# A change to a kernel

A Trainium2 kernel in Tile. Each change is traced through the code before it is run; then its result is given, and at the end why.

## The inputs

From the reference program:

~~~python
D_MODEL = 1024
BATCH = 1
SEQ = 512
DEPTH = 2
HEAD_DIM = 64
BLOCK_Q = 128
ROPE_THETA = 10000.0
LN_EPS = 1e-5
N_SB_HEADS = D_MODEL // (2 * HEAD_DIM)
N_DSA_HEADS = D_MODEL // (2 * HEAD_DIM)
N_IDX_HEADS = 4
IDX_DIM = 64
DSA_TOPK_MAX = 256
N_DIFF_HEADS = D_MODEL // (2 * HEAD_DIM)
DIFF_DIM = HEAD_DIM
D_FF = ((-(-8 * D_MODEL // 3)) + 255) // 256 * 256
SB_W = N_SB_HEADS * HEAD_DIM
DSA_W = N_DSA_HEADS * HEAD_DIM
EVEN_SPLITS = (SB_W, SB_W, SB_W, DSA_W, HEAD_DIM, HEAD_DIM, N_IDX_HEADS * IDX_DIM, IDX_DIM, N_IDX_HEADS)
EVEN_IN = sum(EVEN_SPLITS)
EVEN_OUT = SB_W + DSA_W
DIFF_W = N_DIFF_HEADS * 2 * DIFF_DIM
N_EVEN = (DEPTH + 1) // 2
N_ODD = DEPTH // 2
ALPHA = (2 * DEPTH) ** 0.25
BETA = (8 * DEPTH) ** -0.25
kernel_name = 'hybrid_sb_dsa_diff_block'
F32 = jnp.float32
_drawn_inputs = setup_inputs
def setup_inputs(seed: int = 0) -> dict:
    key = jax.random.key(seed)
    ks = jax.random.split(key, 24)
    def nrm(i, shape, scale):
        return jax.random.normal(ks[i], shape, F32) * scale
    return {
        'x': nrm(0, (BATCH, SEQ, D_MODEL), 1.0),
        'c': nrm(1, (BATCH, D_MODEL), 1.0),
        'positions': jnp.broadcast_to(jnp.arange(SEQ, dtype=jnp.int32), (BATCH, SEQ)),
        'w_mod': nrm(2, (DEPTH, D_MODEL, 6 * D_MODEL), 0.1 * D_MODEL ** -0.5),
        'b_mod': nrm(3, (DEPTH, 6 * D_MODEL), 0.01),
        'w_in_even': nrm(4, (N_EVEN, D_MODEL, EVEN_IN), D_MODEL ** -0.5),
        'w_out_even': nrm(5, (N_EVEN, EVEN_OUT, D_MODEL), BETA * EVEN_OUT ** -0.5),
        'w_in_odd': nrm(6, (N_ODD, D_MODEL, 3 * DIFF_W), D_MODEL ** -0.5),
        'lam_q1': nrm(7, (N_ODD, DIFF_DIM), 0.1),
        'lam_k1': nrm(8, (N_ODD, DIFF_DIM), 0.1),
        'lam_q2': nrm(9, (N_ODD, DIFF_DIM), 0.1),
        'lam_k2': nrm(10, (N_ODD, DIFF_DIM), 0.1),
        'subln_g': 1.0 + nrm(11, (N_ODD, 2 * DIFF_DIM), 0.02),
        'w_out_odd': nrm(12, (N_ODD, DIFF_W, D_MODEL), BETA * DIFF_W ** -0.5),
        'ln_mix_g': 1.0 + nrm(13, (DEPTH, D_MODEL), 0.02),
        'ln_mix_b': nrm(14, (DEPTH, D_MODEL), 0.02),
        'w_gate': nrm(15, (DEPTH, D_MODEL, D_FF), D_MODEL ** -0.5),
        'w_up': nrm(16, (DEPTH, D_MODEL, D_FF), D_MODEL ** -0.5),
        'w_down': nrm(17, (DEPTH, D_FF, D_MODEL), BETA * D_FF ** -0.5),
        'ln_ffn_g': 1.0 + nrm(18, (DEPTH, D_MODEL), 0.02),
        'ln_ffn_b': nrm(19, (DEPTH, D_MODEL), 0.02),
    }
def setup_inputs(seed=0):
    import zlib
    import numpy as np
    out = dict(_drawn_inputs(seed))
    spreads = {}
    factors = {'b_mod': 3.051,
     'lam_q1': 33.536,
     'lam_k1': 52.408,
     'lam_q2': 26.441,
     'lam_k2': 41.327,
     'subln_g': 23.43}
    for name, (base, spread) in spreads.items():
        noise = np.random.default_rng([zlib.crc32(name.encode()), seed]).standard_normal(out[name].shape)
        drawn = base * np.exp(spread * noise) if base else spread * noise
        out[name] = jnp.asarray(drawn.astype(out[name].dtype))
    for name, factor in factors.items():
        out[name] = (out[name] * factor).astype(out[name].dtype)
    return out
~~~

## The kernel

This version passes the check below. Parts that the changes do not touch are left out, as marked.

~~~python
import math
from contextlib import ExitStack
import concourse.bass as bass
import concourse.tile as tile
from concourse import mybir
from concourse._compat import with_exitstack
F32 = mybir.dt.float32
F32R = mybir.dt.float32r
I32 = mybir.dt.int32
AF = mybir.ActivationFunctionType
OP = mybir.AluOpType
AX = mybir.AxisListType
PSUM = bass.MemoryType.PSUM
P = 128
S = 512
D = 1024
KT = D // P
FF = 2816
EPS = 1e-5
ALPHA = 4.0 ** 0.25
NEG = -1e30
TAKEN = -3e38
TAP = None
LAMBDA_INIT = 0.8 - 0.6 * math.exp(-0.3)
TURN_AT = 5
SEGS = [(0, 6), (6, 6), (12, 6), (18, 4)]
HALVES = [(0, 256), (256, 256)]
TWO_PI_A = 6.28125
TWO_PI_B = 0.0019350051879882812
TWO_PI_C = 3.019916050561733e-07
ROUND = 12582912.0
@with_exitstack
def hybrid_kernel(ctx, tc, x, c, positions, w_mod, b_mod, w_in_even, w_out_even, w_in_odd,
                  lam_q1, lam_k1, lam_q2, lam_k2, subln_g, w_out_odd, ln_mix_g, ln_mix_b,
                  w_gate, w_up, w_down, ln_ffn_g, ln_ffn_b, cst, out):
    nc = tc.nc
    pe, act, dve, pool, sp = nc.tensor, nc.scalar, nc.vector, nc.gpsimd, nc.sync
    cp = ctx.enter_context(tc.tile_pool(name="cp", bufs=1))
    sb = ctx.enter_context(tc.tile_pool(name="sb", bufs=1))
    ps = ctx.enter_context(tc.tile_pool(name="ps", bufs=1, space=PSUM))
    def T(tag, shape, dt, bufs, name=None):
        return sb.tile(shape, dt, tag=tag, name=name or tag, bufs=bufs)
    def acc(name="pp"):
        return ps.tile([P, S], F32, tag="pp", name=name, bufs=2)
    def bank(name="z"):
        return ps.tile([P, S], F32, tag="z", name=name, bufs=6)
    def wd(name, dt=F32):
        return T("wd", [P, S], dt, 5, name)
    def ab(name, dt=F32, n=1280):
        return T("ab", [P, 1280], dt, 5, name)[:, :n]
    def r1(name, dt=F32):
        return T("r1", [P, S], dt, 24, name)
    def raw(name="raw"):
        return T("raw", [P, 2048], F32, 2, name)
    ct = cp.tile([P, 2 * P + 2], F32, name="ct")
    sp.dma_start(ct, cst[:, :2 * P + 2])
    ident, swap = ct[:, 0:P], ct[:, P:2 * P]
    inv_col, sign_col = ct[:, 2 * P:2 * P + 1], ct[:, 2 * P + 1:2 * P + 2]
    vr2 = wd("vr2")
    act.dma_start(vr2[65:73, :P], c.rearrange("o (k p) -> (o k) p", p=P))
    for i, v in enumerate((ln_mix_g, ln_mix_b, ln_ffn_g, ln_ffn_b)):
        act.dma_start(vr2[16 * i:16 * i + 16, :P], v.rearrange("l (k p) -> (l k) p", p=P))
    act.dma_start(vr2[64:65, :P], subln_g)
    vr1 = wd("vr1")
    act.dma_start(vr1[:96, :P], b_mod.rearrange("l (k p) -> (l k) p", p=P))
    xa = [cp.tile([P, D], F32, name=f"xa{b}") for b in range(4)]
    for b in range(4):
        act.dma_start(xa[b], x[0, P * b:P * b + P, :])
    ct2 = wd("ct2")
    act.dma_start(ct2, cst[:, 2 * P + 2:6 * P + 2])
    pos_i = wd("pos_i", I32)
    act.dma_start(pos_i, bass.AP(tensor=positions.tensor, offset=positions.offset, ap=[[0, P], [1, S]]))
    lam_in = wd("lam_in")[:, :256].rearrange("p (a b) -> p a b", b=64)
    for i, v in enumerate((lam_q1, lam_k1, lam_q2, lam_k2)):
        act.dma_start(lam_in[:, i, :], bass.AP(tensor=v.tensor, offset=v.offset, ap=[[0, P], [1, 64]]))
    cst_r = cp.tile([P, 5, P], F32R, name="cst_r")
    ident_r, negtri_r, negones_r, bias_sb_r, bias_c_r = (cst_r[:, i, :] for i in range(5))
    bias_c = cp.tile([P, P], F32, name="bias_c")
    ones_m = cp.tile([P, P], F32, name="ones_m")
    dve.memset(ones_m, 1.0)
    mhalf = cp.tile([P, 32], F32, name="mhalf")
    dve.memset(mhalf, -0.5)
    cols1 = cp.tile([P, 96], F32, name="cols1")
    cols2 = cp.tile([P, 96], F32, name="cols2")
    pv = bank("pv")
    pe.transpose(pv[:, :73], vr2[:73, :P], ident[:73, :73])
    dve.tensor_copy(cols2[:, :73], pv[:, :73])
    sc_bc = cp.tile([P, KT, 32], F32, name="sc_bc")
    silu_c = cp.tile([P, KT], F32, name="silu_c")
    act.activation(silu_c, cols2[:, 65:73], AF.Silu)
    dve.tensor_copy(sc_bc, silu_c.unsqueeze(2).to_broadcast([P, KT, 32]))
    pv = bank("pv")
    pe.transpose(pv[:, :96], vr1[:96, :P], ident[:96, :96])
    dve.tensor_copy(cols1, pv[:, :96])
    dve.tensor_copy(ident_r, ident)
    dve.tensor_copy(cst_r[:, 1:5, :].rearrange("p a b -> p (a b)"), ct2)
    dve.tensor_copy(bias_c, ct2[:, 3 * P:4 * P])
    modc = cp.tile([P, 2, 48], F32, name="modc")
    def mod_cols(pm, n, dst, bias):
        s = wd("mods")[:, :n]
        dve.transpose(s, pm)
        dve.tensor_add(dst, s.rearrange("p (m e) -> p m e", e=32)[:, :, 0], bias)
    def quads(t):
        return t.rearrange("k (m q p) -> k q m p", q=4, p=32)
    def mod_start():
        pm = acc("pm")
        for k in range(KT):
            for i in range(2):
                t = ab("wm", n=D)
                sp.dma_start(t, w_mod[0, P * k:P * k + P, D * i:D * i + D])
                for q in range(4):
                    pe.matmul(pm[32 * q:32 * q + 32, 256 * i:256 * i + 256].rearrange("a (m p) -> a m p", p=32), lhsT=sc_bc[:, k, :],
                              rhs=quads(t)[:, q], start=(k == 0 and i == 0), stop=(k == KT - 1), skip_group_check=True)
        mod_cols(pm, S, modc[:, 0, 0:16], cols1[:, 0:16])
    def row_of(v, name):
        t = T("row", [P, D], F32, 2, name)
        sp.dma_start(t, bass.AP(tensor=v.tensor, offset=v.offset, ap=[[0, P], [1, D]]))
        return t
    rows = {}
    def mod_side(l, i):
        if i in (2, 5):
            rows[l, i] = row_of(b_mod[l, D * i:D * i + D], "grow")
        for h in range(2):
            c0 = D * i + S * h
            a = T("wm", [P, S], F32, 3, "macc")
            for k in range(KT):
                t = T("wm", [P, S], F32, 3, "wm")
                sp.dma_start(t, w_mod[l, P * k:P * k + P, c0:c0 + S])
                if k == 0:
                    dve.tensor_scalar(a, t, silu_c[:, 0:1], None, op0=OP.mult)
                else:
                    dve.scalar_tensor_tensor(a, t, silu_c[:, k:k + 1], a, op0=OP.mult, op1=OP.add)
                yield
            pm = acc("pm")
            if i in (2, 5):
                r = rows[l, i][:, S * h:S * h + S]
                pe.matmul(pm, lhsT=ones_m, rhs=a, start=True, stop=True)
                dve.scalar_tensor_tensor(r, pm, 1.0, r, op0=OP.add, op1=OP.add)
            else:
                for q in range(4):
                    pe.matmul(pm[32 * q:32 * q + 32, :P].rearrange("a (m p) -> a m p", p=32), lhsT=ones_m[:, :32], rhs=quads(a)[:, q],
                              start=True, stop=True, skip_group_check=True)
                j = 8 * i + 4 * h
                mod_cols(pm[:, :P], P, modc[:, l, j:j + 4], cols1[:, 48 * l + j:48 * l + j + 4])
    der = cp.tile([P, 18, KT], F32, name="der")
    def mcol(l, i):
        return modc[:, l, 8 * i:8 * i + 8]
    def plus1(j, col):
        dve.tensor_scalar(der[:, j, :], col, 1.0, None, op0=OP.add)
        return der[:, j, :]
    def drain(*gens):
        for g in gens:
            for _ in g:
                pass
    made, filling = set(), [None]
    def need(*tiles):
        while not all(id(t) in made for t in tiles):
            next(filling[0])
    def weave(main, fill, ratio):
        owed = 0.0
        filling[0] = fill
        for cost in main:
            owed += cost * ratio
            while owed > 0:
                got = next(fill, None)
                if got is None:
                    break
                owed -= got
    def chain(*gens):
        for g in gens:
            yield from g
    def beside(main, side, every):
        for i, cost in enumerate(main):
            if i % every == every - 1:
                next(side, None)
            yield cost
    def split_w(src, eng=None):
        n = src.shape[1] * src.shape[2]
        oh, ol = (T(t, [P, 1024], F32R, 4)[:, :n].rearrange("p (k m) -> p k m", m=src.shape[2]) for t in ("wh", "wl"))
        act.activation(oh, src, AF.Copy)
        (eng or dve).tensor_tensor(ol, src, oh, op=OP.subtract)
        return oh, ol
    def mm3(o, a, b, start, stop):
        (ah, al), (bh, bl) = a, b
        pe.matmul(o, lhsT=ah, rhs=bh, start=start, stop=False, skip_group_check=True)
        pe.matmul(o, lhsT=ah, rhs=bl, start=False, stop=False, skip_group_check=True)
        pe.matmul(o, lhsT=al, rhs=bh, start=False, stop=stop, skip_group_check=True)
    hh, hl = [None] * KT, [None] * KT
    def new_h():
        for m in range(KT):
            hh[m] = T("hh", [P, S], F32R, KT)
            hl[m] = T("hl", [P, S], F32R, KT)
    def hk(k, cs):
        return hh[k][:, cs], hl[k][:, cs]
    ALL = slice(0, S)
    def load_cols(w, c0, n):
        t = raw()[:, :KT * n].rearrange("p (k m) -> p k m", m=n)
        sp.dma_start(t, w[:, c0:c0 + n].rearrange("(k p) m -> p k m", p=P))
        return t
    def col_tiles(w, c0, uses):
        for i in range(0, len(uses), 2):
            t = load_cols(w, c0 + P * i, 2 * P)
            for j in range(2):
                yield t[:, :, P * j:P * j + P], uses[i + j]
    def dense(tiles):
        later = None
        for src, use in tiles:
            n = src.shape[-1]
            wh, wl = split_w(src)
            o = acc("po")
            for k in range(KT):
                mm3(o[:n], (wh[:, k, :], wl[:, k, :]), hk(k, ALL), k == 0, k == KT - 1)
                if k == 2 and later:
                    later()
                    later = None
                yield 0.65
            later = use(o)
        if later:
            later()
            yield 0.0
    turn_b = [None]
    def turn_last():
        if turn_b[0]:
            turn_b[0]()
            turn_b[0] = None
    def dense_first(tiles, halves):
        group = [(split_w(src), use, (acc if i < 2 else bank)("pf"), src.shape[-1]) for i, (src, use) in enumerate(tiles)]
        for c0, cn in halves:
            cs = slice(c0, c0 + cn)
            for k in range(KT):
                if k == TURN_AT:
                    turn_last()
                for (wh, wl), use, o, n in group:
                    mm3(o[:n, cs], (wh[:, k, :], wl[:, k, :]), hk(k, cs), k == 0, k == KT - 1)
                yield 0.65 * len(group) * cn / S
        for _, use, o, n in group:
            later = use(o)
            if later:
                later()
    def proj_tokens(w, c0, evac, parts=((0, 1, 2, 3),)):
        ws = []
        for kk in range(0, KT, 4):
            t = raw().rearrange("p (k m) -> p k m", m=S)
            sp.dma_start(t, w[P * kk:P * kk + 4 * P, c0:c0 + S].rearrange("(k p) m -> p k m", p=P))
            for k2 in range(0, 4, 2):
                wh, wl = split_w(t[:, k2:k2 + 2, :])
                ws += [(wh[:, j, :], wl[:, j, :]) for j in range(2)]
        for part in parts:
            os = [bank("pv") for _ in part]
            for k in range(KT):
                if k == TURN_AT:
                    turn_last()
                for b, o in zip(part, os):
                    bs = slice(P * b, P * b + P)
                    mm3(o, hk(k, bs), ws[k], k == 0, k == KT - 1)
                yield 0.65 * len(part)
            for b, o in zip(part, os):
                evac(b, o)
    cos_t = cp.tile([P, S], F32, name="cos_t")
    sin_t = cp.tile([P, S], F32, name="sin_t")
    def rope_tables():
        ang = wd("ang")
        dve.tensor_copy(ang, pos_i)
        dve.tensor_scalar(ang, ang, inv_col, None, op0=OP.mult)
        for t, turn, add in ((sin_t, 0.0, 0.0), (cos_t, 0.25, math.pi / 2)):
            n, r = wd("n"), wd("r")
            dve.tensor_scalar(n, ang, 1.0 / (2 * math.pi), turn, op0=OP.mult, op1=OP.add)
            dve.tensor_scalar(n, n, ROUND, None, op0=OP.add)
# ... lines 269 to 271 left out
            dve.scalar_tensor_tensor(r, n, -TWO_PI_C, r, op0=OP.mult, op1=OP.add)
            dve.tensor_scalar(r, r, add, None, op0=OP.add)
            dve.tensor_scalar(r, r, 3.1415925, -3.1415925, op0=OP.min, op1=OP.max)
            act.activation(t, r, AF.Sin)
        dve.tensor_scalar(sin_t, sin_t, sign_col, None, op0=OP.mult)
    def rope(dst, scale):
        def use(o):
            q = wd("rq")
            act.activation(q, o, AF.Copy, scale=scale)
            def later():
                rot = acc("rot")
                pe.matmul(rot, lhsT=swap, rhs=q, start=True, stop=True)
                t = wd("rt")
                dve.tensor_tensor(t, rot, sin_t, op=OP.mult)
                pool.tensor_tensor(q, q, cos_t, op=OP.mult)
                dve.tensor_tensor(dst, q, t, op=OP.add)
                made.add(id(dst))
            return later
        return use
    def keep(dst, scale=1.0):
        def use(o):
            act.activation(dst, o, AF.Copy, scale=scale)
            made.add(id(dst))
        return use
# ... lines 296 to 303 left out
    def ln_cols(i, g, b, sc, sh):
        G, B = der[:, 2 * i, :], der[:, 2 * i + 1, :]
        dve.scalar_tensor_tensor(G, sc, 1.0, g, op0=OP.add, op1=OP.mult)
        dve.scalar_tensor_tensor(B, sc, 1.0, b, op0=OP.add, op1=OP.mult)
        dve.tensor_tensor(B, B, sh, op=OP.add)
# ... lines 309 to 321 left out
        dve.tensor_scalar(xa[b], xa[b], r, nm, op0=OP.mult, op1=OP.add)
    def turn(bs, cols, g, bb):
        G, B = cols
        n = P * len(bs)
        cs = slice(P * bs[0], P * bs[0] + n)
        if bs[0] == 0:
            new_h()
        per = S // n
        for m0 in range(0, KT, per):
            t = bank("tx")
            for m in range(m0, m0 + per):
                for j, b in enumerate(bs):
                    pe.transpose(t[:, n * (m - m0) + P * j:n * (m - m0) + P * j + P], xa[b][:, P * m:P * m + P], ident)
            for m in range(m0, m0 + per):
                tm = t[:, n * (m - m0):n * (m - m0) + n]
                act.activation(hh[m][:, cs], tm, AF.Identity, scale=G[:, m:m + 1], bias=B[:, m:m + 1])
                h = wd("hf")[:, :n]
                dve.tensor_scalar(h, tm, G[:, m:m + 1], B[:, m:m + 1], op0=OP.mult, op1=OP.add)
                (pool if m % 2 else dve).tensor_tensor(hl[m][:, cs], h, hh[m][:, cs], op=OP.subtract)
        for b in bs:
            if b == 0:
                rows["g"], rows["b"] = row_of(g, "lng"), row_of(bb, "lnb")
            pool.tensor_tensor(xa[b], xa[b], rows["g"], op=OP.mult)
            pool.tensor_tensor(xa[b], xa[b], rows["b"], op=OP.add)
    def norm_to_h(cols, g, b):
        def after(blk, stage):
            if stage == 0:
                ln_block(blk)
            elif blk == 2:
                turn((0, 1), cols, g, b)
            elif blk == 3:
                turn_b[0] = lambda: turn((2, 3), cols, g, b)
        return after
    def rows_w(w, k0, nk, h):
        t = raw()[:, :nk * S].rearrange("p (k m) -> p k m", m=S)
        sp.dma_start(t, w[P * k0:P * k0 + P * nk, S * h:S * h + S].rearrange("(k p) m -> p k m", p=P))
        return t
    def down(w, k0, ops, grow, first):
        nk = len(ops)
        for h in range(2):
            os = [bank("pd") for _ in range(4)]
            for kk in range(0, nk, 2):
                if kk % 4 == 0:
                    t = rows_w(w, k0 + kk, min(4, nk - kk), h)
                wh, wl = split_w(t[:, kk % 4:kk % 4 + 2, :])
                for j in range(2):
                    for b in range(4):
                        bs = slice(P * b, P * b + P)
                        oh, ol = ops[kk + j]
                        mm3(os[b], (oh[:, bs], ol[:, bs]), (wh[:, j, :], wl[:, j, :]), kk + j == 0, kk + j == nk - 1)
                        yield 0.65
            for b in range(4):
                partial(os[b], b, h, grow, first)
    def down_last(w, k0, ops, grow, after):
        assert len(ops) == 4
        ws = {}
# ... lines 378 to 393 left out
    def ffn(l, grow, after):
        pend = None
        for si, (f0, nf) in enumerate(SEGS):
# ... lines 397 to 405 left out
            def gate_use(g):
                def use(o):
                    act.activation(g, o, AF.Silu)
                return use
            for f2 in range(f0, f0 + nf, 2):
                tg = load_cols(w_gate[l], P * f2, 256)
                tu = load_cols(w_up[l], P * f2, 256)
                tiles = []
                for j in range(2):
                    js = slice(P * j, P * j + P)
                    g = wd("sg")
                    tiles += [(tg[:, :, js], gate_use(g)), (tu[:, :, js], up_use(g))]
                if si == 0 and f2 == 0:
                    yield from dense_first(tiles, HALVES)
                else:
                    yield from dense(tiles)
            if pend:
                yield from down(w_down[l], *pend, grow(), si == 1)
            pend = (f0, ops)
        yield from down_last(w_down[l], *pend, grow(), after)
    mod_start()
    xt = [r1("xt") for _ in range(KT)]
    for m in range(KT):
        px = bank("px")
        for b in range(4):
            pe.transpose(px[:, P * b:P * b + P], xa[b][:, P * m:P * m + P], ident)
        (dve.tensor_copy if m % 2 else act.copy)(xt[m], px)
    new_h()
    scp = plus1(12, mcol(0, 1))
    for m in range(KT):
        s1, s2 = scp[:, m:m + 1], mcol(0, 0)[:, m:m + 1]
        act.activation(hh[m], xt[m], AF.Identity, scale=s1, bias=s2)
        dve.tensor_scalar(xt[m], xt[m], s1, s2, op0=OP.mult, op1=OP.add)
        (pool if m % 2 else dve).tensor_tensor(hl[m], xt[m], hh[m], op=OP.subtract)
    rope_tables()
    W = w_in_even[0]
    if TAP:
        TAP(nc,'modc0',modc[:,0,:16]); TAP(nc,'cos',cos_t); TAP(nc,'sin',sin_t)
        for m in range(KT): TAP(nc,f'h0_{m}',hh[m]); TAP(nc,f'l0_{m}',hl[m])
    kix, qix = r1("kix"), [r1("qix") for _ in range(2)]
    vd = cp.tile([P, 4, 68], F32, name="vd")
    vw = wd("vw")
    tk = raw()[:, :KT * P].rearrange("p (k m) -> p k m", m=P)
    for j in range(2):
        sp.dma_start(tk[:, :, 64 * j:64 * j + 64], W[:, 2432:2496].rearrange("(k p) m -> p k m", p=P))
    tq = load_cols(W, 2176, 256)
    tv = raw()[:, :KT * 68].rearrange("p (k m) -> p k m", m=68)
    sp.dma_start(tv[:, :, :64], W[:, 2112:2176].rearrange("(k p) m -> p k m", p=P))
    sp.dma_start(tv[:, :, 64:68], W[:, 2496:2500].rearrange("(k p) m -> p k m", p=P))
    def use_vw(o):
        act.activation(vw[:68, :], o[:68, :], AF.Copy)
    drain(dense_first([(tk, rope(kix, 1.0)), (tq[:, :, 0:P], rope(qix[0], 0.125)), (tq[:, :, P:256], rope(qix[1], 0.125)),
                       (tv, use_vw)], ((0, S),)))
    pv = bank("pv")
    for b in range(4):
        pe.transpose(pv[:, 68 * b:68 * b + 68], vw[:68, P * b:P * b + P], ident[:68, :68])
    dve.tensor_copy(vd.rearrange("p b m -> p (b m)"), pv[:, :272])
    wix = cp.tile([P, 4, 4], F32, name="wix")
    dve.tensor_scalar(wix, vd[:, :, 64:68], 0.5, None, op0=OP.mult)
    if TAP: TAP(nc,'kix',kix); TAP(nc,'qix0',qix[0]); TAP(nc,'vd',vd); TAP(nc,'wix',wix)
    maskb = {0: bias_c_r}
    scores = {}
    def index_scores():
        for i in range(3, 0, -1):
            n = P * (i + 1)
            sc = r1("score")[:, :n]
            scores[i] = sc
            dve.memset(sc[:, :P * i], 0.0)
# ... lines 474 to 497 left out
    oT = [None] * 8
    def put_o(hp, o):
        a, b = r1("o_h", F32R), r1("o_l", F32R)
        act.activation(a, o, AF.Copy)
        dve.tensor_tensor(b, o, a, op=OP.subtract)
        oT[hp] = (a, b)
    STRIP = ((0, 0, 0, 512), (1, 0, 512, 384), (2, 0, 1024, 256), (1, 384, 896, 128))
    SPAN = ((0, 0, 512), (1, 512, 1024), (2, 1024, 1280))
    def sb_heads(qk):
        Z, WT = {}, {}
        def scores_of(h):
            q, k = qk[h // 2]
            need(q, k)
            pb = 64 * (h % 2)
            z = Z[h] = [bank("za"), bank("zb"), bank("zc")]
            for s, (i, f, _, n) in enumerate(STRIP):
                pe.matmul(z[i][:, f:f + n], lhsT=k[pb:pb + 64, P * s:P * s + P], rhs=q[pb:pb + 64, P * s:S],
                          start=(f == 0), stop=False, skip_group_check=True)
                pe.matmul(z[i][:, f:f + P], lhsT=ident_r, rhs=bias_sb_r, start=False, stop=True, skip_group_check=True)
            l, hi, lo = ab("l"), ab("hi", F32R), ab("lo", F32R)
            for i, a, b in SPAN:
                zi, e = z[i][:, :b - a], slice(a, b)
                act.activation(l[:, e], zi, AF.Abs)
                act.activation(l[:, e], l[:, e], AF.Exp, scale=-1.0)
                act.activation(l[:, e], l[:, e], AF.Ln, bias=1.0)
                dve.scalar_tensor_tensor(l[:, e], zi, 0.0, l[:, e], op0=OP.max, op1=OP.add)
                dve.tensor_copy(hi[:, e], l[:, e])
                pool.tensor_tensor(lo[:, e], l[:, e], hi[:, e], op=OP.subtract)
            WT[h] = hi, lo
            return 2.3
        def suffix(h):
            z, (hi, lo) = Z[h], WT[h]
            for s in (0, 1, 3, 2):
                i, f, _, n = STRIP[s]
                for s2 in range(s, 4):
                    _, _, c2, n2 = STRIP[s2]
                    for op in (hi, lo):
                        pe.matmul(z[i][:, f + n - n2:f + n], lhsT=negtri_r if s2 == s else negones_r,
                                  rhs=op[:, c2:c2 + n2], start=False, stop=True, skip_group_check=True)
            w = ab("w")
            for i, a, b in SPAN:
                act.activation(w[:, a:b], z[i][:, :b - a], AF.Exp)
            WT[h] = w
            return 2.1
        def mix(hp):
            o = Z[2 * hp + 1][0]
            for j in range(2):
                h = 2 * hp + j
                for s, (_, _, c0, n) in enumerate(STRIP):
                    pe.matmul(o[64 * j:64 * j + 64, S - n:S], lhsT=v_sb[s][:, 64 * h:64 * h + 64], rhs=WT[h][:, c0:c0 + n],
                              start=(s == 0), stop=(s == 3), skip_group_check=True)
            put_o(hp, o)
            return 4.2
        yield scores_of(0)
        yield scores_of(1)
        for hp in range(4):
            yield suffix(2 * hp)
            if hp < 3:
                yield scores_of(2 * hp + 2)
            yield suffix(2 * hp + 1)
            yield mix(hp)
            if hp < 3:
                yield scores_of(2 * hp + 3)
    def softmax_rows(i, q, k, pb, e, ssum, mask):
        n = P * (i + 1)
        z = bank("zq")[:, :n]
        pe.matmul(z, lhsT=q[pb:pb + 64, P * i:P * i + P], rhs=k[pb:pb + 64, :n], start=True, stop=False, skip_group_check=True)
        pe.matmul(z[:, n - mask.shape[1]:], lhsT=ident_r, rhs=mask, start=False, stop=True, skip_group_check=True)
        nm = T("nm", [P, 1], F32, 8)
        dve.tensor_reduce(nm, z, axis=AX.X, op=OP.max, negate=True)
        act.activation(e, z, AF.Exp, bias=nm, accum_out=ssum)
    def transposed(e, i, eng):
# ... lines 570 to 578 left out
        return a
    def pipeline(units, stages):
        st = [{} for _ in units]
        last = max(lag for _, lag in stages)
        for t in range(len(units) + last):
            for f, lag in stages:
                u = t - lag
                if 0 <= u < len(units):
                    yield f(units[u], st[u])
    def dsa_heads(qd, kd):
        O = {}
        def one(u, st):
            h, i = u
            e = st["e"] = ab("e", n=P * (i + 1))
            ss = T("ss", [P, 2], F32, 8)
            softmax_rows(i, qd[h // 2], kd, 64 * (h % 2), e, ss[:, 0:1], maskb[i])
            dve.reciprocal(ss[:, 1:2], ss[:, 0:1])
            dve.tensor_scalar(e, e, ss[:, 1:2], None, op0=OP.mult)
            return 0.27 * (i + 1)
        def two(u, st):
            h, i = u
            st["t"] = transposed(st["e"], i, act if i > 1 else dve)
            return 0.11 * (i + 1)
        def three(u, st):
            h, i = u
            pb = 64 * (h % 2)
            if (h // 2) not in O:
                O[h // 2] = bank("o_dsa")
            o = O[h // 2]
            for s in range(i + 1):
                pe.matmul(o[pb:pb + 64, P * i:P * i + P], lhsT=vd[:, s, :64], rhs=st["t"][:, P * s:P * s + P],
                          start=(s == 0), stop=(s == i), skip_group_check=True)
            if h % 2 and i == 3:
                put_o(4 + h // 2, o)
            return 0.22 * (i + 1)
        yield from pipeline([(h, i) for h in range(8) for i in range(4)], ((one, 0), (two, 1), (three, 2)))
    qk_sb = [(r1("q_sb"), r1("k_sb")) for _ in range(4)]
    kd, qd = None, []
    def even_rest():
        nonlocal kd
        for hp in range(1, 4):
            if hp % 2 == 0:
                t[0] = load_cols(W, 128 * hp, 256), load_cols(W, 512 + 128 * hp, 256)
            js = slice(P * (hp % 2), P * (hp % 2) + P)
            yield from dense([(t[0][0][:, :, js], keep(qk_sb[hp][0], 0.125)), (t[0][1][:, :, js], keep(qk_sb[hp][1]))])
        tk = raw()[:, :KT * P].rearrange("p (k m) -> p k m", m=P)
        for j in range(2):
            sp.dma_start(tk[:, :, 64 * j:64 * j + 64], W[:, 2048:2112].rearrange("(k p) m -> p k m", p=P))
        kd = r1("kd")
        for hp in range(4):
            qd.append(r1("q_dsa"))
        yield from dense(chain([(tk, rope(kd, 1.0))], col_tiles(W, 1536, [rope(q, 0.125) for q in qd])))
    drain(index_scores())
    topk = top_keys()
    drain(beside(proj_tokens(W, 1024, evac_v), topk, 1))
    t = [(load_cols(W, 0, 256), load_cols(W, 512, 256))]
    drain(beside(dense([(t[0][0][:, :, 0:P], keep(qk_sb[0][0], 0.125)), (t[0][1][:, :, 0:P], keep(qk_sb[0][1]))]), topk, 2))
    rest = beside(even_rest(), topk, 2)
    mods0 = chain(mod_side(0, 2), mod_side(0, 3), mod_side(0, 4))
    weave(beside(sb_heads(qk_sb), mods0, 1), beside(rest, mods0, 3), 1.2)
    drain(rest)
    for _ in topk:
        pass
    if TAP:
        for m in range(1,4): TAP(nc,f'maskb{m}',maskb[m])
    drain(mods0)
    rest = down(w_out_even[0], 0, oT[:4], rows[0, 2], True)
    weave(dsa_heads(qd, kd), rest, 0.6)
    drain(rest)
    if TAP:
        for m in range(KT): TAP(nc,f'o0_{m}',oT[m][0])
    cols = ln_cols(0, cols2[:, 0:8], cols2[:, 16:24], mcol(0, 4), mcol(0, 3))
    drain(down_last(w_out_even[0], 4, oT[4:], rows[0, 2], norm_to_h(cols, ln_mix_g[0], ln_mix_b[0])))
    cols1c = []
    def mods_ffn0():
        yield from mod_side(0, 5)
        yield from mod_side(1, 0)
        yield from mod_side(1, 1)
        yield from mod_side(1, 3)
        yield from mod_side(1, 4)
    mods = mods_ffn0()
    def after_ffn0(blk, stage):
        if not cols1c:
            drain(mods)
            cols1c.append(norm_to_h(ln_cols(1, cols2[:, 32:40], cols2[:, 48:56], mcol(1, 1), mcol(1, 0)), ln_ffn_g[0], ln_ffn_b[0]))
        cols1c[0](blk, stage)
    drain(beside(ffn(0, lambda: rows[0, 5], after_ffn0), mods, 4))
    W = w_in_odd[0]
    lam = cp.tile([P, 8], F32, name="lam")
    for i in range(2):
        pr = wd("lam_p")[:, :64]
        dve.tensor_tensor(pr, lam_in[:, 2 * i, :], lam_in[:, 2 * i + 1, :], op=OP.mult)
        dve.tensor_reduce(lam[:, i:i + 1], pr, axis=AX.X, op=OP.add)
        act.activation(lam[:, 2 + i:3 + i], lam[:, i:i + 1], AF.Exp)
    dve.tensor_tensor(lam[:, 4:5], lam[:, 2:3], lam[:, 3:4], op=OP.subtract)
    dve.tensor_scalar(lam[:, 5:6], lam[:, 4:5], LAMBDA_INIT, None, op0=OP.add)
    lam_c = lam[:, 5:6]
    sub_g = cp.tile([P, 1], F32, name="sub_g")
    dve.tensor_scalar(sub_g, cols2[:, 64:65], 1.0 - LAMBDA_INIT, None, op0=OP.mult)
    v_od = {}
    def evac_vo(h2):
        def evac(b, o):
            v_od[b, h2] = r1("v_od")
            act.activation(v_od[b, h2], o, AF.Copy)
        return evac
    drain(proj_tokens(W, 2048, evac_vo(0), ((0, 1), (2, 3))))
    drain(proj_tokens(W, 2048 + S, evac_vo(1)))
    def diff_heads(qk):
        O = {}
        def one(u, st):
            h, i = u
            q, k = qk[h]
            need(q, k)
            n = P * (i + 1)
            es = [ab("e", n=512)[:, :n] for _ in range(2)]
            ss, rr = T("ss", [P, 2], F32, 8), T("rr", [P, 2], F32, 8)
            for cc in range(2):
                softmax_rows(i, q, k, 64 * cc, es[cc], ss[:, cc:cc + 1], bias_c_r)
            dve.reciprocal(rr, ss)
            dve.tensor_tensor(rr[:, 1:2], rr[:, 1:2], lam_c, op=OP.mult)
            dve.tensor_scalar(es[1], es[1], rr[:, 1:2], None, op0=OP.mult)
            dve.scalar_tensor_tensor(es[0], es[0], rr[:, 0:1], es[1], op0=OP.mult, op1=OP.subtract)
            st["e"] = es[0]
            return 0.43 * (i + 1) + 0.1
        def two(u, st):
            h, i = u
            st["t"] = transposed(st["e"], i, act)
            return 0.11 * (i + 1)
        def three(u, st):
            h, i = u
            if h not in O:
                O[h] = bank("o_df")
            o = O[h]
            for s in range(i + 1):
                pe.matmul(o[:, P * i:P * i + P], lhsT=st["t"][:, P * s:P * s + P], rhs=v_od[s, h // 4][:, P * (h % 4):P * (h % 4) + P],
                          start=(s == 0), stop=(s == i), skip_group_check=True)
            if i == 3:
                oc = wd("oc")
                dve.tensor_scalar(oc, o, 2.0 ** 64, -2.0 ** 64, op0=OP.min, op1=OP.max)
                sq = wd("sq")
                act.activation(sq, oc, AF.Square, scale=1.0 / 16)
                r = T("st", [P, 4, 4], F32, 2)
                dve.tensor_reduce(r[:, 0, :], sq.rearrange("p (i e) -> p i e", e=P), axis=AX.X, op=OP.add)
                dve.tensor_scalar(r[:, 1, :], r[:, 0, :], 2.0 ** 120, None, op0=OP.is_lt)
                dve.tensor_scalar(r[:, 2, :], r[:, 0, :], 2.0 ** 121, 2.0, op0=OP.min, op1=OP.mult)
                dve.tensor_scalar(r[:, 2, :], r[:, 2, :], EPS, None, op0=OP.add)
                pool.tensor_tensor(r[:, 3, :], r[:, 2, :], mhalf[:, :4], op=OP.pow)
                dve.tensor_tensor(r[:, 3, :], r[:, 3, :], r[:, 1, :], op=OP.mult)
                on = st["on"] = wd("on")
                dve.tensor_tensor(on.rearrange("p (i e) -> p i e", e=P), o.rearrange("p (i e) -> p i e", e=P),
                                  r[:, 3, :].unsqueeze(2).to_broadcast([P, 4, P]), op=OP.mult)
            return 0.22 * (i + 1)
        def four(u, st):
            h, i = u
            if i < 3:
                return 0.0
            po = bank("po")
            for j in range(4):
                pe.transpose(po[:, P * j:P * j + P], st["on"][:, P * j:P * j + P], ident)
            of = wd("of")
            dve.tensor_scalar(of, po, sub_g, None, op0=OP.mult)
            a, b = r1("o_h", F32R), r1("o_l", F32R)
            act.activation(a, of, AF.Copy)
            pool.tensor_tensor(b, of, a, op=OP.subtract)
            oT[h] = (a, b)
            return 0.43
        yield from pipeline([(h, i) for h in range(8) for i in range(4)], ((one, 0), (two, 1), (three, 2), (four, 4)))
    qk_od = [(r1("q_od"), r1("k_od")) for _ in range(8)]
    def odd_rest(h0, h1):
        for h in range(h0, h1):
            if h % 2 == 0:
                t[0] = load_cols(W, P * h, 256), load_cols(W, D + P * h, 256)
            js = slice(P * (h % 2), P * (h % 2) + P)
            yield from dense([(t[0][0][:, :, js], rope(qk_od[h][0], 0.125)), (t[0][1][:, :, js], rope(qk_od[h][1], 1.0))])
    mods1 = mod_side(1, 2)
    oT = [None] * 8
    drain(odd_rest(0, 1))
    rest = beside(odd_rest(1, 8), mods1, 4)
    def odd_fill():
        yield from rest
        drain(mods1)
        yield from down(w_out_odd[0], 0, oT[:4], rows[1, 2], True)
    rest2 = odd_fill()
    weave(diff_heads(qk_od), rest2, 1.5)
    drain(rest2)
    if TAP:
        for m in range(KT): TAP(nc,f'o1_{m}',oT[m][0])
    cols = ln_cols(2, cols2[:, 8:16], cols2[:, 24:32], mcol(1, 4), mcol(1, 3))
    drain(down_last(w_out_odd[0], 4, oT[4:], rows[1, 2], norm_to_h(cols, ln_mix_g[1], ln_mix_b[1])))
    def finish(b, stage):
        if stage:
            return
        r, nm = ln_rows(b)
        if b == 0:
            rows["g"], rows["b"] = row_of(ln_ffn_g[1], "lng"), row_of(ln_ffn_b[1], "lnb")
        for h in range(2):
            cs = slice(S * h, S * h + S)
            e = pool if h else dve
            t = xa[b][:, cs]
            act.activation(t, t, AF.Identity, scale=r, bias=nm)
# ... lines 779 to 782 left out
_INS = ['x', 'c', 'positions', 'w_mod', 'b_mod', 'w_in_even', 'w_out_even', 'w_in_odd', 'lam_q1', 'lam_k1',
        'lam_q2', 'lam_k2', 'subln_g', 'w_out_odd', 'ln_mix_g', 'ln_mix_b', 'w_gate', 'w_up', 'w_down',
        'ln_ffn_g', 'ln_ffn_b']
def shape_constants():
# ... lines 787 to 798 left out
    a[:, 2 * P] = np.tile(inv, 4)
    a[:, 2 * P + 1] = np.where((i % 64) < 32, -1.0, 1.0)
    return a
def build(tc, args):
    hybrid_kernel(tc, *args)
def kernel(**inputs):
# ... lines 805 to 809 left out
    for name in _INS:
        a = _np.ascontiguousarray(inputs[name])
        arrays[f"in_{name}_dram"] = a
        args.append(nc.dram_tensor(f"in_{name}_dram", a.shape, mybir.dt.from_np(a.dtype), kind="ExternalInput").ap())
    a = shape_constants()
    arrays["in_cst_dram"] = a
    args.append(nc.dram_tensor("in_cst_dram", a.shape, F32, kind="ExternalInput").ap())
    args.append(nc.dram_tensor("out_0_dram", (1, S, D), F32, kind="ExternalOutput").ap())
# ... lines 818 to 822 left out
~~~

## The check

Each version is built for the chip and then run in the instruction-level simulator with its race detector on. The run must end, and the outputs must be finite and agree with the reference within bounds. A version can fail by a data race, a semaphore race, a deadlock, NaN or inf, wrong values, a read of memory that it has not written, or a refusal by the build. The simulator fills memory that was never written with NaN and refuses most reads of bytes that still belong to an earlier tile. Tile gives a tile its slot at its first write; tiles of one tag take their slots in the order in which the code first writes them, while other ready work may be reordered; a deadlock over slots is found when the kernel is built.

## Change 1, to the kernel above

~~~diff
--- before.py
+++ after.py
@@ -23,6 +23,9 @@
 TAP = None
 LAMBDA_INIT = 0.8 - 0.6 * math.exp(-0.3)
 TURN_AT = 5
+SB_FILL = 0.85
+DSA_FILL = 0.75
+DIFF_FILL = 1.5
 SEGS = [(0, 6), (6, 6), (12, 6), (18, 4)]
 HALVES = [(0, 256), (256, 256)]
 TWO_PI_A = 6.28125
@@ -53,26 +56,24 @@
     def raw(name="raw"):
         return T("raw", [P, 2048], F32, 2, name)
     ct = cp.tile([P, 2 * P + 2], F32, name="ct")
+    crow = cp.tile([KT, P], F32, name="crow")
+    sp.dma_start(crow, c.rearrange("o (k p) -> (o k) p", p=P))
     sp.dma_start(ct, cst[:, :2 * P + 2])
     ident, swap = ct[:, 0:P], ct[:, P:2 * P]
     inv_col, sign_col = ct[:, 2 * P:2 * P + 1], ct[:, 2 * P + 1:2 * P + 2]
-    vr2 = wd("vr2")
-    act.dma_start(vr2[65:73, :P], c.rearrange("o (k p) -> (o k) p", p=P))
-    for i, v in enumerate((ln_mix_g, ln_mix_b, ln_ffn_g, ln_ffn_b)):
-        act.dma_start(vr2[16 * i:16 * i + 16, :P], v.rearrange("l (k p) -> (l k) p", p=P))
-    act.dma_start(vr2[64:65, :P], subln_g)
-    vr1 = wd("vr1")
-    act.dma_start(vr1[:96, :P], b_mod.rearrange("l (k p) -> (l k) p", p=P))
     xa = [cp.tile([P, D], F32, name=f"xa{b}") for b in range(4)]
     for b in range(4):
-        act.dma_start(xa[b], x[0, P * b:P * b + P, :])
+        sp.dma_start(xa[b], x[0, P * b:P * b + P, :])
+    vr1 = wd("vr1")
+    pool.dma_start(vr1[:96, :P], b_mod.rearrange("l (k p) -> (l k) p", p=P))
+    vr2 = wd("vr2")
+    for i, v in enumerate((ln_mix_g, ln_mix_b, ln_ffn_g, ln_ffn_b)):
+        pool.dma_start(vr2[16 * i:16 * i + 16, :P], v.rearrange("l (k p) -> (l k) p", p=P))
+    pool.dma_start(vr2[64:65, :P], subln_g)
+    pos_i = wd("pos_i", I32)
+    pool.dma_start(pos_i, bass.AP(tensor=positions.tensor, offset=positions.offset, ap=[[0, P], [1, S]]))
     ct2 = wd("ct2")
-    act.dma_start(ct2, cst[:, 2 * P + 2:6 * P + 2])
-    pos_i = wd("pos_i", I32)
-    act.dma_start(pos_i, bass.AP(tensor=positions.tensor, offset=positions.offset, ap=[[0, P], [1, S]]))
-    lam_in = wd("lam_in")[:, :256].rearrange("p (a b) -> p a b", b=64)
-    for i, v in enumerate((lam_q1, lam_k1, lam_q2, lam_k2)):
-        act.dma_start(lam_in[:, i, :], bass.AP(tensor=v.tensor, offset=v.offset, ap=[[0, P], [1, 64]]))
+    pool.dma_start(ct2, cst[:, 2 * P + 2:6 * P + 2])
     cst_r = cp.tile([P, 5, P], F32R, name="cst_r")
     ident_r, negtri_r, negones_r, bias_sb_r, bias_c_r = (cst_r[:, i, :] for i in range(5))
     bias_c = cp.tile([P, P], F32, name="bias_c")
@@ -81,17 +82,19 @@
     mhalf = cp.tile([P, 32], F32, name="mhalf")
     dve.memset(mhalf, -0.5)
     cols1 = cp.tile([P, 96], F32, name="cols1")
-    cols2 = cp.tile([P, 96], F32, name="cols2")
-    pv = bank("pv")
-    pe.transpose(pv[:, :73], vr2[:73, :P], ident[:73, :73])
-    dve.tensor_copy(cols2[:, :73], pv[:, :73])
+    cols2 = cp.tile([P, 65], F32, name="cols2")
     sc_bc = cp.tile([P, KT, 32], F32, name="sc_bc")
     silu_c = cp.tile([P, KT], F32, name="silu_c")
-    act.activation(silu_c, cols2[:, 65:73], AF.Silu)
+    pv = bank("pv")
+    pe.transpose(pv[:, :KT], crow, ident[:KT, :KT])
+    act.activation(silu_c, pv[:, :KT], AF.Silu)
     dve.tensor_copy(sc_bc, silu_c.unsqueeze(2).to_broadcast([P, KT, 32]))
     pv = bank("pv")
     pe.transpose(pv[:, :96], vr1[:96, :P], ident[:96, :96])
     dve.tensor_copy(cols1, pv[:, :96])
+    pv = bank("pv")
+    pe.transpose(pv[:, :65], vr2[:65, :P], ident[:65, :65])
+    dve.tensor_copy(cols2, pv[:, :65])
     dve.tensor_copy(ident_r, ident)
     dve.tensor_copy(cst_r[:, 1:5, :].rearrange("p a b -> p (a b)"), ct2)
     dve.tensor_copy(bias_c, ct2[:, 3 * P:4 * P])
@@ -102,16 +105,34 @@
         dve.tensor_add(dst, s.rearrange("p (m e) -> p m e", e=32)[:, :, 0], bias)
     def quads(t):
         return t.rearrange("k (m q p) -> k q m p", q=4, p=32)
-    def mod_start():
-        pm = acc("pm")
-        for k in range(KT):
-            for i in range(2):
-                t = ab("wm", n=D)
-                sp.dma_start(t, w_mod[0, P * k:P * k + P, D * i:D * i + D])
+    der = cp.tile([P, 18, KT], F32, name="der")
+    def mod_start(c4):
+        pm = bank("pm")[:, :P]
+        w = w_mod[0].rearrange("(k p) (j c) -> p k j c", p=P, j=6)
+        for k0 in range(0, KT, 2):
+            t = ab("wm", n=D).rearrange("p (k j c) -> p k j c", k=2, j=2)
+            for k in range(2):
+                sp.dma_start(t[:, k], w[:, k0 + k, 0:2, 256 * c4:256 * c4 + 256])
+            for k in range(2):
+                v = t[:, k].rearrange("k j (m q p) -> k q (j m) p", q=4, p=32)
                 for q in range(4):
-                    pe.matmul(pm[32 * q:32 * q + 32, 256 * i:256 * i + 256].rearrange("a (m p) -> a m p", p=32), lhsT=sc_bc[:, k, :],
-                              rhs=quads(t)[:, q], start=(k == 0 and i == 0), stop=(k == KT - 1), skip_group_check=True)
-        mod_cols(pm, S, modc[:, 0, 0:16], cols1[:, 0:16])
+                    pe.matmul(pm[32 * q:32 * q + 32, :].rearrange("a (m p) -> a m p", p=32), lhsT=sc_bc[:, k0 + k, :], rhs=v[:, q],
+                              start=(k0 + k == 0), stop=(k0 + k == KT - 1), skip_group_check=True)
+        s = wd("mods")[:, :P]
+        dve.transpose(s, pm)
+        for j in range(2):
+            m = 8 * j + 2 * c4
+            dve.tensor_add(modc[:, 0, m:m + 2], s.rearrange("p (j m e) -> p j m e", j=2, e=32)[:, j, :, 0], cols1[:, m:m + 2])
+        dve.tensor_scalar(der[:, 12, 2 * c4:2 * c4 + 2], modc[:, 0, 8 + 2 * c4:10 + 2 * c4], 1.0, None, op0=OP.add)
+    def h_start(m):
+        px = bank("px")
+        for b in range(4):
+            pe.transpose(px[:, P * b:P * b + P], xa[b][:, P * m:P * m + P], ident)
+        t = r1("xt")
+        s1, s2 = der[:, 12, m:m + 1], modc[:, 0, m:m + 1]
+        act.activation(hh[m], px, AF.Identity, scale=s1, bias=s2)
+        dve.tensor_scalar(t, px, s1, s2, op0=OP.mult, op1=OP.add)
+        (pool if m % 2 else dve).tensor_tensor(hl[m], t, hh[m], op=OP.subtract)
     def row_of(v, name):
         t = T("row", [P, D], F32, 2, name)
         sp.dma_start(t, bass.AP(tensor=v.tensor, offset=v.offset, ap=[[0, P], [1, D]]))
@@ -142,7 +163,6 @@
                               start=True, stop=True, skip_group_check=True)
                 j = 8 * i + 4 * h
                 mod_cols(pm[:, :P], P, modc[:, l, j:j + 4], cols1[:, 48 * l + j:48 * l + j + 4])
-    der = cp.tile([P, 18, KT], F32, name="der")
     def mcol(l, i):
         return modc[:, l, 8 * i:8 * i + 8]
     def plus1(j, col):
@@ -223,13 +243,15 @@
         if turn_b[0]:
             turn_b[0]()
             turn_b[0] = None
-    def dense_first(tiles, halves):
+    def dense_first(tiles, halves, before=None):
         group = [(split_w(src), use, (acc if i < 2 else bank)("pf"), src.shape[-1]) for i, (src, use) in enumerate(tiles)]
         for c0, cn in halves:
             cs = slice(c0, c0 + cn)
             for k in range(KT):
                 if k == TURN_AT:
                     turn_last()
+                if before:
+                    before(k)
                 for (wh, wl), use, o, n in group:
                     mm3(o[:n, cs], (wh[:, k, :], wl[:, k, :]), hk(k, cs), k == 0, k == KT - 1)
                 yield 0.65 * len(group) * cn / S
@@ -272,8 +294,10 @@
             dve.scalar_tensor_tensor(r, n, -TWO_PI_C, r, op0=OP.mult, op1=OP.add)
             dve.tensor_scalar(r, r, add, None, op0=OP.add)
             dve.tensor_scalar(r, r, 3.1415925, -3.1415925, op0=OP.min, op1=OP.max)
-            act.activation(t, r, AF.Sin)
+            last = act.activation(t, r, AF.Sin)
         dve.tensor_scalar(sin_t, sin_t, sign_col, None, op0=OP.mult)
+        with tc.issue_after(last.ins):
+            act.preload_act_table_set("natural_log_exp_and_others")
     def rope(dst, scale):
         def use(o):
             q = wd("rq")
@@ -336,13 +360,17 @@
                 tm = t[:, n * (m - m0):n * (m - m0) + n]
                 act.activation(hh[m][:, cs], tm, AF.Identity, scale=G[:, m:m + 1], bias=B[:, m:m + 1])
                 h = wd("hf")[:, :n]
-                dve.tensor_scalar(h, tm, G[:, m:m + 1], B[:, m:m + 1], op0=OP.mult, op1=OP.add)
+                act.activation(h, tm, AF.Identity, scale=G[:, m:m + 1], bias=B[:, m:m + 1])
                 (pool if m % 2 else dve).tensor_tensor(hl[m][:, cs], h, hh[m][:, cs], op=OP.subtract)
-        for b in bs:
-            if b == 0:
-                rows["g"], rows["b"] = row_of(g, "lng"), row_of(bb, "lnb")
-            pool.tensor_tensor(xa[b], xa[b], rows["g"], op=OP.mult)
-            pool.tensor_tensor(xa[b], xa[b], rows["b"], op=OP.add)
+        if bs[-1] == 3:
+            scaled.append((g, bb))
+    scaled = []
+    def residual():
+        g, b = scaled.pop()
+        g, b = row_of(g, "lng"), row_of(b, "lnb")
+        for blk in range(4):
+            pool.tensor_tensor(xa[blk], xa[blk], g, op=OP.mult)
+            pool.tensor_tensor(xa[blk], xa[blk], b, op=OP.add)
     def norm_to_h(cols, g, b):
         def after(blk, stage):
             if stage == 0:
@@ -417,31 +445,16 @@
                     tiles += [(tg[:, :, js], gate_use(g)), (tu[:, :, js], up_use(g))]
                 if si == 0 and f2 == 0:
                     yield from dense_first(tiles, HALVES)
+                    residual()
                 else:
                     yield from dense(tiles)
             if pend:
                 yield from down(w_down[l], *pend, grow(), si == 1)
             pend = (f0, ops)
         yield from down_last(w_down[l], *pend, grow(), after)
-    mod_start()
-    xt = [r1("xt") for _ in range(KT)]
-    for m in range(KT):
-        px = bank("px")
-        for b in range(4):
-            pe.transpose(px[:, P * b:P * b + P], xa[b][:, P * m:P * m + P], ident)
-        (dve.tensor_copy if m % 2 else act.copy)(xt[m], px)
+    W = w_in_even[0]
     new_h()
-    scp = plus1(12, mcol(0, 1))
-    for m in range(KT):
-        s1, s2 = scp[:, m:m + 1], mcol(0, 0)[:, m:m + 1]
-        act.activation(hh[m], xt[m], AF.Identity, scale=s1, bias=s2)
-        dve.tensor_scalar(xt[m], xt[m], s1, s2, op0=OP.mult, op1=OP.add)
-        (pool if m % 2 else dve).tensor_tensor(hl[m], xt[m], hh[m], op=OP.subtract)
     rope_tables()
-    W = w_in_even[0]
-    if TAP:
-        TAP(nc,'modc0',modc[:,0,:16]); TAP(nc,'cos',cos_t); TAP(nc,'sin',sin_t)
-        for m in range(KT): TAP(nc,f'h0_{m}',hh[m]); TAP(nc,f'l0_{m}',hl[m])
     kix, qix = r1("kix"), [r1("qix") for _ in range(2)]
     vd = cp.tile([P, 4, 68], F32, name="vd")
     vw = wd("vw")
@@ -454,8 +467,13 @@
     sp.dma_start(tv[:, :, 64:68], W[:, 2496:2500].rearrange("(k p) m -> p k m", p=P))
     def use_vw(o):
         act.activation(vw[:68, :], o[:68, :], AF.Copy)
+    def before(k):
+        if k % 2 == 0:
+            mod_start(k // 2)
+            h_start(k)
+            h_start(k + 1)
     drain(dense_first([(tk, rope(kix, 1.0)), (tq[:, :, 0:P], rope(qix[0], 0.125)), (tq[:, :, P:256], rope(qix[1], 0.125)),
-                       (tv, use_vw)], ((0, S),)))
+                       (tv, use_vw)], ((0, S),), before))
     pv = bank("pv")
     for b in range(4):
         pe.transpose(pv[:, 68 * b:68 * b + 68], vw[:68, P * b:P * b + P], ident[:68, :68])
@@ -589,6 +607,7 @@
         O = {}
         def one(u, st):
             h, i = u
+            need(kd, qd[h // 2])
             e = st["e"] = ab("e", n=P * (i + 1))
             ss = T("ss", [P, 2], F32, 8)
             softmax_rows(i, qd[h // 2], kd, 64 * (h % 2), e, ss[:, 0:1], maskb[i])
@@ -611,11 +630,10 @@
             if h % 2 and i == 3:
                 put_o(4 + h // 2, o)
             return 0.22 * (i + 1)
-        yield from pipeline([(h, i) for h in range(8) for i in range(4)], ((one, 0), (two, 1), (three, 2)))
+        yield from pipeline([(h, i) for h in range(8) for i in range(4)], ((one, 0), (two, 2), (three, 3)))
     qk_sb = [(r1("q_sb"), r1("k_sb")) for _ in range(4)]
-    kd, qd = None, []
+    kd, qd = r1("kd"), [r1("q_dsa") for _ in range(4)]
     def even_rest():
-        nonlocal kd
         for hp in range(1, 4):
             if hp % 2 == 0:
                 t[0] = load_cols(W, 128 * hp, 256), load_cols(W, 512 + 128 * hp, 256)
@@ -624,9 +642,6 @@
         tk = raw()[:, :KT * P].rearrange("p (k m) -> p k m", m=P)
         for j in range(2):
             sp.dma_start(tk[:, :, 64 * j:64 * j + 64], W[:, 2048:2112].rearrange("(k p) m -> p k m", p=P))
-        kd = r1("kd")
-        for hp in range(4):
-            qd.append(r1("q_dsa"))
         yield from dense(chain([(tk, rope(kd, 1.0))], col_tiles(W, 1536, [rope(q, 0.125) for q in qd])))
     drain(index_scores())
     topk = top_keys()
@@ -635,15 +650,18 @@
     drain(beside(dense([(t[0][0][:, :, 0:P], keep(qk_sb[0][0], 0.125)), (t[0][1][:, :, 0:P], keep(qk_sb[0][1]))]), topk, 2))
     rest = beside(even_rest(), topk, 2)
     mods0 = chain(mod_side(0, 2), mod_side(0, 3), mod_side(0, 4))
-    weave(beside(sb_heads(qk_sb), mods0, 1), beside(rest, mods0, 3), 1.2)
-    drain(rest)
+    rest = beside(rest, mods0, 3)
+    weave(beside(sb_heads(qk_sb), mods0, 1), rest, SB_FILL)
     for _ in topk:
         pass
     if TAP:
         for m in range(1,4): TAP(nc,f'maskb{m}',maskb[m])
-    drain(mods0)
-    rest = down(w_out_even[0], 0, oT[:4], rows[0, 2], True)
-    weave(dsa_heads(qd, kd), rest, 0.6)
+    def even_fill(rest):
+        yield from rest
+        drain(mods0)
+        yield from down(w_out_even[0], 0, oT[:4], rows[0, 2], True)
+    rest = even_fill(rest)
+    weave(dsa_heads(qd, kd), rest, DSA_FILL)
     drain(rest)
     if TAP:
         for m in range(KT): TAP(nc,f'o0_{m}',oT[m][0])
@@ -665,6 +683,9 @@
     drain(beside(ffn(0, lambda: rows[0, 5], after_ffn0), mods, 4))
     W = w_in_odd[0]
     lam = cp.tile([P, 8], F32, name="lam")
+    lam_in = wd("lam_in")[:, :256].rearrange("p (a b) -> p a b", b=64)
+    for i, v in enumerate((lam_q1, lam_k1, lam_q2, lam_k2)):
+        sp.dma_start(lam_in[:, i, :], bass.AP(tensor=v.tensor, offset=v.offset, ap=[[0, P], [1, 64]]))
     for i in range(2):
         pr = wd("lam_p")[:, :64]
         dve.tensor_tensor(pr, lam_in[:, 2 * i, :], lam_in[:, 2 * i + 1, :], op=OP.mult)
@@ -682,6 +703,7 @@
             act.activation(v_od[b, h2], o, AF.Copy)
         return evac
     drain(proj_tokens(W, 2048, evac_vo(0), ((0, 1), (2, 3))))
+    residual()
     drain(proj_tokens(W, 2048 + S, evac_vo(1)))
     def diff_heads(qk):
         O = {}
@@ -690,7 +712,8 @@
             q, k = qk[h]
             need(q, k)
             n = P * (i + 1)
-            es = [ab("e", n=512)[:, :n] for _ in range(2)]
+            e = ab("e", n=1024)
+            es = [e[:, S * j:S * j + n] for j in range(2)]
             ss, rr = T("ss", [P, 2], F32, 8), T("rr", [P, 2], F32, 8)
             for cc in range(2):
                 softmax_rows(i, q, k, 64 * cc, es[cc], ss[:, cc:cc + 1], bias_c_r)
@@ -742,7 +765,7 @@
             pool.tensor_tensor(b, of, a, op=OP.subtract)
             oT[h] = (a, b)
             return 0.43
-        yield from pipeline([(h, i) for h in range(8) for i in range(4)], ((one, 0), (two, 1), (three, 2), (four, 4)))
+        yield from pipeline([(h, i) for h in range(8) for i in range(4)], ((one, 0), (two, 2), (three, 3), (four, 5)))
     qk_od = [(r1("q_od"), r1("k_od")) for _ in range(8)]
     def odd_rest(h0, h1):
         for h in range(h0, h1):
@@ -759,7 +782,7 @@
         drain(mods1)
         yield from down(w_out_odd[0], 0, oT[:4], rows[1, 2], True)
     rest2 = odd_fill()
-    weave(diff_heads(qk_od), rest2, 1.5)
+    weave(diff_heads(qk_od), rest2, DIFF_FILL)
     drain(rest2)
     if TAP:
         for m in range(KT): TAP(nc,f'o1_{m}',oT[m][0])
~~~

### Trace

**Step 1, hunks in order.**
- New constants SB_FILL, DSA_FILL, DIFF_FILL.
- `crow` [8,128] in `cp`; `xa` loads move to SP; `vr1`, `vr2`, `pos_i`, `ct2` (tag `wd`) load from GpSimd; `lam_in` leaves the start.
- `cols2` shrinks to 65 columns; `silu_c` reads PSUM `pv` directly.
- `mod_start(c4)` works in quarters: tag `ab`, a `z` bank, `modc`, `der[:,12]`. `h_start(m)` uses `z`, `r1`, `hh`, `hl`.
- `dense_first` gains `before(k)`.
- `rope_tables` gains an activation table preload.
- `turn` computes `h` on ScalarE; the row scaling moves to `residual()` (tag `row`, 2 slots).
- `kd`, `qd` are created early; `dsa_heads` gains a `need`; pipeline lags grow.
- `even_fill` carries unfinished projections into the DSA weave.
- `lam_in` is loaded late; `diff_heads` uses one `ab` tile per unit.

**Step 2, start-up rows.** `crow` gets all 8 rows from `c`. The transpose gives `pv[:, :8]` on 128 partitions, and Silu reads exactly that. `vr2` rows: i=0 writes 0..15, i=3 writes 48..63, `subln_g` writes 64, and the transpose reads `vr2[:65]`. The last use is `cols2[:, 64:65]`, inside 65 columns. The old columns 65..72 fed only Silu. The GpSimd DMAs have equal dtypes on both sides, so no cast arises, and SWDGE may carry plain copies anyway. Every byte read has a writer.

**Step 3, `mod_start` indices.** `t` is 1024 = 2·2·256. With c4=0, k0=0, two DMAs fill `t[:,0]` and `t[:,1]`, each [128,2,256]. In `"k j (m q p) -> k q (j m) p"`, 256 = m·4·32 gives m=2; j steps 256 and m steps 128, so (j m) is a uniform step of 128, count 4. `v[:, q]` is [128,4,32], matching the output [32,4,32]. `start` is set at k=0 for each q, each in its own quadrant. The Trainium skill's PSUM page says `first_mm` clears bits per bank and quadrant, so quadrants do not disturb each other. Trips k=1..7 add; k0=6, k=1 stops.

The 32×32 transpose puts value (m,q,p) at partition 32q+p, column 32(j·2+m). `[:, j, :, 0]` picks two columns. For c4=3, j=1: m=14, so `modc[:,0,14:16]` and `cols1[:,14:16]`, features 1024+768 onwards, which agree. `der[:,12,6:8]` takes `modc[:,0,14:16]`+1.

**Step 4, `h_start` order.** Trip k=0: `mod_start(0)` writes columns 0,1, then `h_start(0)` and `h_start(1)` read them. Trip k=4 gives c4=2, columns 4,5. Trip k=6 ends with 7. Odd trips find theirs made. `new_h()` precedes `drain(dense_first(...))`, so `hh[m]` names live tiles. GpSimd touches only `t`, `hh`, `hl` in SBUF.

**Step 5, do the banks run out in that loop?** Slots of `z`: 6. `pf` for i=2,3 stay held through all 8 trips. Each even trip adds one `pm` and two `px`, all short, so four slots rotate among them. Would a fixed rotation strand them behind `pf`? Tile allocates from a free pool, and `dsa_heads` already holds `o_dsa` across many `zq` banks, more than a six-slot ring could allow. The `pp` pair is `pf` 0 and 1; `rot` waits only for the ScalarE copy of `pf` 0. No cycle.

**Step 6, `row` slots at `residual`.** `beside(ffn(0,...), mods, 4)` calls `mods` on the fourth yield of `dense_first`, so `grow` (0,5) is written before `lng`, `lnb`. Live: `grow` in one slot, `lng` in the slot of the finished `grow` (0,2); `lnb` has none. Does `lnb` wait for itself? `grow` (0,5) ends only after the down projections, which need the scaled `xa`. But `lng` is released after four products `xa[blk]*g`, and product 1 does not read `xa[0]+b`. The products are ready work and can go ahead of the blocked add; then `lnb` gets the slot. This closes by reordering, a thin spot. At the odd `residual()`, `grow` (0,5) is done, and `mods1` starts later, so two slots suffice.

**Step 7, `scaled` and `xa`.** The `turn_b` lambda runs at k==5, with bs=(2,3) appending once. Each `residual()` follows a `dense_first` or `proj_tokens` that passes k==5, and pops once. The next `down` comes later in each case. The transposes of `xa` precede the scaling in code, so Tile orders them. `h` on ScalarE uses the same G and B.

**Step 8, `need(kd, qd[...])`.** `even_rest` calls `rope(kd,...)` on the same objects; `later` adds `id(dst)`. `filling[0]` is `even_fill`, which finishes `rest` before `down`, so the loop ends. `oT[:4]` is read after `sb_heads` completes; `rows[0, 2]` after `drain(mods0)`. `topk` is emptied before the DSA weave, hence `maskb` is complete by whatever `top_keys` does (partly left out).

**Step 9, longer lags on `ab`.** At trip t: `e` of t, t-1, t-2, plus at most two results if `transposed` (left out) also uses `ab`: five of five. Diff now takes one tile of 1024 per unit, halves at 0 and 512, n ≤ 512. For `z` in diff: four `pd`, one `o_df`, one of `zq`, `tp` or `po`; `zq` is freed by its Exp.

**Step 10, `wd` and `lam_in`.** Five slots: `vr1`, `vr2`, `pos_i`, `ct2`, `ang`; `n` then waits for an evacuated one. `lam_in` is filled by four DMAs before its product reads it.

**Step 11, SBUF bytes.** Printed `sb` tags: 10240+25600+49152+16384+8192+6144+32768+32768 plus 896 small = 182144. `cp`, padded, with `crow` 512 and `cols2` 288: 29664. Sum 211808 against about 212,800 usable, about 1,000 left; growth is 416. Tags in left-out lines are unknown, so the total cannot be closed; the printed part fits.

**Step 12, preload.** `last.ins` is the cosine activation, and `issue_after` orders the preload behind it on ScalarE. The set name exists in the Trainium skill's ScalarE page, which also says a load is placed before each activation needing one, so values should not depend on the preload. Whether the builder accepts that call is not printed.

**Step 13, weighing.** No certain fault was found. Remaining doubts are the space margin, the preload call, and a slot cycle at `lnb`. The riskiest new access is `lnb`'s first write, closed by `pool.tensor_tensor(xa[blk], xa[blk], g, op=OP.mult)` being independent between blocks. The forecast is a pass.

Verdict before the run: it passes the check (chance of passing: 77 in 100).

### Result

The version passed the check.

## Why change 1 passed

A near version deadlocked:

~~~text
DeadlockException: Deadlock detected!
Tile pm_283 (needed by I-287, InstMatmult from kernel.py::119) is waiting for a slot of tag 'pp' of pool 'ps' (bufs=2); all of that tag's slots are held by pf_175, pf_180.
Tile wm_387 (needed by I-388, InstDMACopy from kernel.py::115) is waiting for a slot of tag 'ab' of pool 'sb' (bufs=5); all of that tag's slots are held by wm_284, wm_295, wm_306, wm_317, wm_376.
Tile px_517 (needed by I-518, InstMatmult from kernel.py::130) is waiting for a slot of tag 'z' of pool 'ps' (bufs=6); all of that tag's slots are held by pf_185, pf_190, px_333, px_342, px_425, px_434.
[cut]
~~~

From that version to this one:

~~~diff
--- before.py
+++ after.py
@@ -108,5 +108,5 @@
     der = cp.tile([P, 18, KT], F32, name="der")
     def mod_start(c4):
-        pm = acc("pm")[:, :P]
+        pm = bank("pm")[:, :P]
         w = w_mod[0].rearrange("(k p) (j c) -> p k j c", p=P, j=6)
         for k0 in range(0, KT, 2):
~~~

The easiest place to break was the accumulator that `mod_start` opens inside `dense_first`. There `group` names its accumulators with `(acc if i < 2 else bank)("pf")` before the first `before(k)`: two from tag `pp`, which has `bufs=2`, and two from tag `z`, which has `bufs=6`. Those four get their slots at their first matmuls in k=0, which come after `before(0)`, and hold them until the last k and their `use`. So the first call's `pm` can still be served from `pp`, and the call in `before(2)` is the first to find both slots held.

In the passing version `pm = bank("pm")[:, :P]` draws from `z`, where four slots stay free for the short `pm` and `px` tiles. The near version wrote `acc("pm")`. Its message shows the outcome: `pm_283` waits on `pp`, whose two slots are held by `pf_175` and `pf_180`. Those cannot end before later k steps, which need `hh` and `hl` from later `h_start` calls, which need the modulation that `pm_283` would accumulate.

The other two lines are likely consequences: `wm` tiles queue behind that matmul and fill `ab`, and `px` tiles fill the rest of `z` beside `pf_185` and `pf_190`. The deciding rule, slots held until the last use, comes from the code's `bufs` and the message.

On a chip. No chip run of this version is shown, and a pass in the simulator leaves that open.

The trace in hindsight. The forecast was right. Step 5 decided it: `pm` and `px` rotate through the four `z` slots that `pf` leaves. It never stated that `pm` in `pp` would have closed a cycle, though it placed both early `pf` tiles there. Step 8 leaves `maskb` to the partly left-out `top_keys`, step 11's sum covers the printed tags only, step 9 rests on the left-out `transposed`, and step 6 on reordering by the scheduler. The pass settles for the build that the `row` slots, the space and the `preload_act_table_set` call were accepted.

To carry over. When a helper that allocates a PSUM tile is moved inside a loop whose accumulators are already open, count the tag's slots those accumulators hold and check that the helper's tag still has one free.
